# A change to a kernel

A Trainium2 kernel in Tile. Each change is traced through the code before it is run; then its result is given, and at the end why.

## The reference

~~~python
import numpy as np
def setup_inputs():
    batch, seq, dim = 16, 512, 1024
    num_heads = 16
    return {
        "x": np.random.randn(batch, seq, dim).astype(np.float32),
        "cos": np.random.randn(seq, dim // num_heads // 2).astype(np.float32),
        "sin": np.random.randn(seq, dim // num_heads // 2).astype(np.float32),
        "num_heads": num_heads,
    }
def reference(x: np.ndarray, cos: np.ndarray, sin: np.ndarray, num_heads: int) -> np.ndarray:
    batch, seq, dim = x.shape
    head_dim = dim // num_heads
    half_dim = head_dim // 2
    x = x.reshape(batch, seq, num_heads, head_dim)
    x1, x2 = x[..., :half_dim], x[..., half_dim:]
    cos = cos[None, :, None, :]
    sin = sin[None, :, None, :]
    rotated = np.concatenate([
        x1 * cos - x2 * sin,
        x1 * sin + x2 * cos
    ], axis=-1)
    return rotated.astype(np.float32)
import numpy as _np_drawn
_drawn = setup_inputs
def setup_inputs():
    _np_drawn.random.seed(119921227)
    return _drawn()
~~~

## The kernel

This version passes the check below.

~~~python
import dataclasses
from contextlib import ExitStack
import concourse.bass as bass
import concourse.tile as tile
from concourse import bass_utils, masks, mybir
from concourse._compat import with_exitstack
@with_exitstack
def kernel_body(
    ctx: ExitStack,
    tc: tile.TileContext,
    x: bass.AP,
    cos: bass.AP,
    sin: bass.AP,
    num_heads: int,
    out: bass.AP,
):
    nc = tc.nc
    P = nc.NUM_PARTITIONS
    batch, seq, dim = x.shape
    nh = num_heads
    hd = dim // nh
    half = hd // 2
    bf16 = mybir.dt.bfloat16
    f32 = mybir.dt.float32
    nb = 2
    nslabs = batch // nb
    rpp = nb * seq // P
    W = rpp * dim
    TP = seq // (2 * rpp)
    TS = P // TP
    TW = 2 * rpp * half
    out_flat = out.rearrange("b s h d -> b s (h d)")
    singles = ctx.enter_context(tc.tile_pool(name="singles", bufs=1))
    pairs = ctx.enter_context(tc.tile_pool(name="pairs", bufs=3))
    psum = ctx.enter_context(tc.tile_pool(
        name="psum", bufs=1, space=bass.MemoryType.PSUM))
    def view(t, offset, *dims):
        return dataclasses.replace(t, offset=t.offset + offset,
                                   ap=[t.ap[0], *[list(d) for d in dims]])
    places = [pairs.tile([P, 2 * W], f32, tag="pair", name="pair") for _ in range(3)]
    def here(s, n=1):
        return view(places[s // 2 % 3], s % 2 * W, (1, n * W))
    def there(t, s, n=1):
        return bass.AP(tensor=t.tensor, offset=t.offset + s // 2 * 2 * P * W + s % 2 * W,
                       ap=[[2 * W, P], [1, n * W]])
    def issue(out, in_):
        tc.keep_in_program_order(nc.sync.dma_start(out=out, in_=in_))
    def load(s, n=1, parts=slice(None)):
        issue(here(s, n)[parts], there(x, s, n)[parts])
    def store(s, n=1, parts=slice(None)):
        issue(there(out_flat, s, n)[parts], here(s, n)[parts])
    EVEN, ODD = slice(0, P, 2), slice(1, P, 2)
    blank = singles.tile([1, 3 * P], f32, tag="blank")
    nc.vector.memset(view(blank, 0, (1, P)), 0.0)
    for i, (t, src) in enumerate(((out_flat, None), (cos, 1), (sin, 2))):
        far = bass.AP(tensor=t.tensor, offset=t.offset, ap=[[P, 1], [1, P]])
        near = view(blank, i * P, (1, P))
        tc.keep_in_program_order(nc.scalar.dma_start(
            out=near if src else far, in_=far if src else near))
    load(0)
    cos_sb = singles.tile([P, TW], f32, tag="cos_sb")
    sin_sb = singles.tile([P, TW], f32, tag="sin_sb")
    for t, src in ((cos_sb, cos), (sin_sb, sin)):
        nc.vector.memset(t, 0.0)
        issue(t[::TS], bass.AP(
            tensor=src.tensor, offset=src.offset, ap=[[TW, TP], [1, TW]]))
    load(1)
    for s in (2, 4):
        load(s, 2)
    pick = singles.tile([P, 2 * P], bf16, tag="pick")
    nc.gpsimd.memset(pick, 0.0)
    for g in range(2):
        part = view(pick, g * P, (TP, P // TP), (1, TP))
        nc.gpsimd.affine_select(
            out=part, in_=part, compare_op=mybir.AluOpType.not_equal,
            fill=1.0 - 2.0 * g, base=0, pattern=[[0, P // TP], [-TS, TP]],
            channel_multiplier=1)
    tab1 = singles.tile([P, 2 * TW], bf16, tag="tab1")
    for i, t in enumerate((cos_sb, sin_sb)):
        nc.vector.tensor_copy(out=view(tab1, i * TW, (1, TW)), in_=t)
    accs, tabs = [], []
    for h in range(2):
        acc = psum.tile([P, 2 * rpp * hd], f32, tag=f"acc{h}", name="acc")
        for i in range(2):
            for f in range(2):
                nc.tensor.matmul(
                    view(acc, i * rpp * hd + f * half, (hd, rpp), (1, half)),
                    view(pick, i * f * P, (1, P)),
                    view(tab1, i * TW + h * rpp * half, (half, rpp), (1, half)),
                    start=True, stop=True)
        accs.append(acc)
        tabs.append(singles.tile([P, 2 * rpp * hd], bf16, tag=f"tab{h}", name="tab"))
    nc.vector.tensor_copy(out=tabs[0], in_=accs[0])
    passes = []
    for s in range(nslabs):
        r = 0
        for n in {0: (4, 4), nslabs - 1: (4, 2, 2)}.get(s, (rpp,)):
            passes.append((s, r, n))
            r += n
    def halves(u):
        s, r, n = u
        t = here(s).bitcast(bf16)
        return [view(t, (2 * r + i * n) * dim, (1, n * dim)) for i in range(2)]
    def cast(u):
        s, r, n = u
        copy(halves(u)[0], view(here(s), r * dim, (1, n * dim)))
    def copy(out, in_):
        tc.keep_in_program_order(nc.scalar.copy(out=out, in_=in_))
    for i, u in enumerate(passes):
        s, r, n = u
        if i == 0:
            cast(u)
            cast(passes[1])
            copy(tabs[1], accs[1])
            cast(passes[2])
        elif s > 0:
            for v in passes:
                if v[0] == s + 1:
                    cast(v)
        lo, up = halves(u)
        for t, a in ((up, 0), (lo, rpp * hd)):
            nc.vector.tensor_mul(
                out=t, in0=lo,
                in1=view(tabs[s % 2], a + r * hd, (hd, n), (0, nh), (1, hd)))
        nc.vector.tensor_add(
            out=up, in0=up, in1=view(lo, half, (hd, n * nh), (-half, 2), (1, half)))
        copy(view(here(s), r * dim, (1, n * dim)), up)
        if s == 1:
            for act in (store, load):
                for parts in (EVEN, ODD):
                    act(0 if act is store else 6, 2, parts)
        elif s % 2 and r + n == rpp:
            store(s - 1, 2)
_INS = ['x', 'cos', 'sin', 'num_heads']
_OUTS = [((16, 512, 16, 64), 'float32')]
_NUMBERS = {'num_heads': 16}
def kernel(**inputs):
    import numpy as _np
    import concourse.bacc as _bacc
    import concourse.tile as _tile
    from concourse import mybir as _mybir
    from concourse.bass_utils import run_bass_kernel_spmd as _run
    nc = _bacc.Bacc("TRN2", target_bir_lowering=False, num_devices=1)
    arrays, args = {}, []
    for name in _INS:
        if name in _NUMBERS:
            args.append(_NUMBERS[name])
            continue
        a = _np.ascontiguousarray(inputs[name])
        if a.dtype.kind in "iu":
            a = a.astype(_np.int64)
        arrays[f"in_{name}_dram"] = a
        args.append(nc.dram_tensor(f"in_{name}_dram", a.shape, _mybir.dt.from_np(a.dtype), kind="ExternalInput").ap())
    for i, (shape, dtype) in enumerate(_OUTS):
        dt = _mybir.dt.from_np(_np.dtype(dtype))
        args.append(nc.dram_tensor(f"out_{i}_dram", shape, dt, kind="ExternalOutput").ap())
    with _tile.TileContext(nc) as tc:
        kernel_body(tc, *args)
    r = _run(nc, [arrays], core_ids=[0])
    got = tuple(r.results[0][f"out_{i}_dram"] for i in range(len(_OUTS)))
    return got[0]
~~~

## The check

Each version is built for the chip and then run in the instruction-level simulator with its race detector on. The run must end, and the outputs must be finite and agree with the reference within bounds. A version can fail by a data race, a semaphore race, a deadlock, NaN or inf, wrong values, a read of memory that it has not written, or a refusal by the build. The simulator fills memory that was never written with NaN and refuses most reads of bytes that still belong to an earlier tile. Tile gives a tile its slot at its first write; tiles of one tag take their slots in the order in which the code first writes them, while other ready work may be reordered; a deadlock over slots is found when the kernel is built. The race detector takes semaphore waits and drains, with what follows from them, as order. Queue order serves between TensorE's matmuls and transposes, except in the row-tile case below; on another engine it does not order a compute instruction's write after an earlier compute instruction's read, whatever the distance. It also counts as data races, when nothing orders them, two engines on one PSUM bank and 32-partition quadrant, reads included; two matmuls from different row tiles of one tiling mode into one bank and quadrant; and two Pool instructions in which different Q7 cores both read or both write the same 16 partitions, the cores being counted from each operand's start partition. A wait on an engine's compute instruction covers its earlier compute instructions. Most reads of SBUF or PSUM bytes last written under another tensor's name are refused, padding included.

## Change 1, to the kernel above

~~~diff
--- before.py
+++ after.py
@@ -91,10 +91,11 @@
         accs.append(acc)
         tabs.append(singles.tile([P, 2 * rpp * hd], bf16, tag=f"tab{h}", name="tab"))
     nc.vector.tensor_copy(out=tabs[0], in_=accs[0])
+    LATE = 4
     passes = []
     for s in range(nslabs):
         r = 0
-        for n in {0: (4, 4), nslabs - 1: (4, 2, 2)}.get(s, (rpp,)):
+        for n in {0: (4, 4), 3: (LATE, rpp - LATE), nslabs - 1: (4, 2, 2)}.get(s, (rpp,)):
             passes.append((s, r, n))
             r += n
     def halves(u):
@@ -113,9 +114,9 @@
             cast(passes[1])
             copy(tabs[1], accs[1])
             cast(passes[2])
-        elif s > 0:
+        elif s > 0 and not r:
             for v in passes:
-                if v[0] == s + 1:
+                if v[0] == s + 1 and v != (3, 0, LATE):
                     cast(v)
         lo, up = halves(u)
         for t, a in ((up, 0), (lo, rpp * hd)):
@@ -124,7 +125,13 @@
                 in1=view(tabs[s % 2], a + r * hd, (hd, n), (0, nh), (1, hd)))
         nc.vector.tensor_add(
             out=up, in0=up, in1=view(lo, half, (hd, n * nh), (-half, 2), (1, half)))
-        copy(view(here(s), r * dim, (1, n * dim)), up)
+        if s == 1:
+            m = (n - 1) * dim
+            copy(view(here(s), 0, (1, m)), view(up, 0, (1, m)))
+            cast((3, 0, LATE))
+            copy(view(here(s), m, (1, dim)), view(up, m, (1, dim)))
+        else:
+            copy(view(here(s), r * dim, (1, n * dim)), up)
         if s == 1:
             for act in (store, load):
                 for parts in (EVEN, ODD):
~~~

### Trace

1. The diff, hunk by hunk.
- Hunk 1 adds `LATE = 4` and splits slab 3 into passes (3,0,4) and (3,4,4). It touches `passes` and the index ranges of `halves`, `cast` and the table view.
- Hunk 2 makes the look-ahead casts run only when `r` is 0 and skips the cast of (3,0,4) there.
- Hunk 3 splits the write-back copy of slab 1 into m elements and then `dim` elements, with `cast((3, 0, LATE))` between them. All three are ScalarE copies on tag `pair`. No PSUM bank, pool or explicit semaphore changes.

2. Constants. `nb`=2, `nslabs`=8, `rpp`=2·512/128=8, `W`=8192 fp32, `dim`=1024, `hd`=64, `half`=32. Slab s lives in `places[s // 2 % 3]` at offset `s % 2 * W`. Slabs 0,1 use place 0, slabs 2,3 place 1, slabs 4,5 place 2 and slabs 6,7 place 0 again. New `passes`: (0,0,4), (0,4,4), (1,0,8), (2,0,8), (3,0,4), (3,4,4), (4,0,8), (5,0,8), (6,0,8), (7,0,4), (7,4,2), (7,6,2). The first three entries are unchanged, so `passes[1]` and `passes[2]` name the same casts as before.

3. Is every pass cast exactly once, and before its compute?
- i=0 casts (0,0,4), (0,4,4), (1,0,8).
- i=1 has s=0: none.
- i=2 (s=1, r=0) casts (2,0,8) in the look-ahead, then (3,0,4) in the new branch.
- i=3 (s=2) loops over the slab-3 passes, skips (3,0,4) and casts (3,4,4).
- i=4 (3,0,4) casts (4,0,8).
- i=5 (3,4,4) has r=4, so `not r` is false and slab 4 is not cast again. A second cast would have read bf16 bytes as fp32; this guard prevents it.
- i=6, 7, 8 cast slab 5, slab 6 and the three slab-7 passes.
- i=9 to 11 find no slab 8.
Each of the twelve passes gets one cast, earlier in program order than its `tensor_mul`.

4. Byte ranges in slab 3, per partition, relative to `here(3)`. A row is 4096 bytes in fp32. `halves` gives bf16 offsets `(2 * r + i * n) * dim`.
- (3,0,4): `lo` is bf16 elements 0 to 4096, bytes 0 to 8192; `up` is bytes 8192 to 16384; the fp32 source is bytes 0 to 16384.
- (3,4,4): `lo` is bytes 16384 to 24576; `up` is bytes 24576 to 32768; the source is bytes 16384 to 32768.
The two passes are disjoint, so casting them at different times cannot disturb either. The table view for r=4 starts at `a + r * hd`: 256 to 512 for `up` and 768 to 1024 for `lo`, inside the 1024 elements of `tabs[1]`. Row 4 of slab 3 meets table row 4, as the reference needs.

5. Who writes slab 3 before the early cast reads it? `load(2, 2)` in `for s in (2, 4): load(s, 2)` writes all 2W elements of place 1 under the tile `pair`, before the loop. The cast at i=2 reads that tile on ScalarE, and Tile derives the read-after-write wait from the access history. The read is of written bytes under the same name.

6. The split write-back of slab 1 (r=0, n=8). `up` is bf16 elements 8192 to 16384, bytes 16384 to 32768. m = 7·1024 = 7168.
- Copy A writes fp32 elements 0 to 7168, bytes 0 to 28672, and reads `up` elements 0 to 7168, bytes 16384 to 30720.
- Copy B writes elements 7168 to 8192, bytes 28672 to 32768, and reads `up` elements 7168 to 8192, bytes 30720 to 32768.
Does A destroy what B reads? A stops writing at byte 28672, below 30720. B's source survives A.

7. Does either copy overwrite its own unread source? In A, output element k ends at byte 4k+4, and the next unread source element k+1 starts at 16384+2k+2. The write stays behind while 2k ≤ 16382, which holds for k below 7168. In B, with j = k−7168, the write ends at 28672+4j+4 and the next source starts at 30720+2j+2. The write stays behind while 2j ≤ 2046, true for j up to 1023, the last element. An ascending pass gives right values in both. How ScalarE treats overlapping operands the Trainium skill does not say.

8. Write after read on ScalarE. B writes bytes 28672 to 30720, which A reads as `up` elements 6144 to 7168. By the check's rule, queue order on ScalarE does not order a write after an earlier read, so a semaphore wait is needed. Both accesses are views of the tile `places[0]` with overlapping ranges. Tile tracks write-after-read from the tile's access history and generates the semaphores, and nothing here is inside `tile_critical`. `keep_in_program_order` in `copy` adds issue order; it is not counted on as the wait.

9. Could the instruction in between change that wait? The neighbours on ScalarE are A, then `cast((3, 0, LATE))`, then B. The cast touches place 1 only, so it shares no bytes with A or B. B's required tick is A's completion, and Tile emits a wait when that tick is ahead of what the engine has observed. The cast has no dependency on A, so it does not advance the observed tick past A, and the wait stays on B. Whether the builder drops same-engine write-after-read waits at some distance is not in the printed lines. The split itself also shows the one-instruction copy turned into two with a real overlap, which makes this the exposed access.

10. Stores. At s=1, `store(0, 2, EVEN/ODD)` reads place 0 after A and B in program order, then `load(6, 2, …)` refills it; the cast of slab 6 is at i=7. For slab 3, `r + n == rpp` is false at (3,0,4), where 4 ≠ 8, and true at (3,4,4), so `store(2, 2)` runs once, after both write-backs. `store(4, 2)` and `store(6, 2)` are unchanged. All eight slabs reach the output.

11. Deadlock and legality. ScalarE order follows program order, and every dependency points to an earlier instruction: the early cast needs only `load(2, 2)`, issued ahead of the stores on the sync queue. No cycle forms. No tile is added, so space is unchanged. The new operands are SBUF views with aligned starts, and 7168 elements is within the 64K free size in the Trainium skill, "ScalarE: Activation LUTs".

12. Weighing. Casts, ranges, table rows and stores close on printed lines, so wrong values, NaN and unwritten reads are not expected. The riskiest new access is `copy(view(here(s), m, (1, dim)), view(up, m, (1, dim)))`, which overwrites bytes 28672 to 30720 that copy A reads. It is closed by both being tracked views of one tile from `pairs.tile(..., tag="pair")`, for which Tile supplies the wait. A missing wait there would show as a data race, which is possible but not shown by the code. The version is forecast to pass.

Verdict before the run: it passes the check (chance of passing: 80 in 100).

### Result

The version passed the check.

## Why change 1 passed

A near version gave wrong values:

~~~text
output 0 (16, 512, 16, 64): relative error 3.559e-01 (under 2e-2 is asked for); farthest at (9, 50, 11, 21): 6.5 for -12.372306823730469
~~~

From that version to this one:

~~~diff
--- before.py
+++ after.py
@@ -115,5 +115,5 @@
             copy(tabs[1], accs[1])
             cast(passes[2])
-        elif s > 0:
+        elif s > 0 and not r:
             for v in passes:
                 if v[0] == s + 1 and v != (3, 0, LATE):
~~~

The weak point was the look-ahead cast, which works in place and must run once per pass. The rule comes from the code: `cast` reads a pass as fp32 and writes bf16 over its first half, so a repeat reads its own output.

Plain `elif s > 0` was safe in the kernel before the change. Only slabs 0 and 7 had several passes; `s > 0` excludes slab 0, and no slab 8 exists. Splitting slab 3 enters the branch twice, and `not r` shuts out (3,4,4).

Without it, (4,0,8) is cast twice. Bytes 0 to 16384 already hold bf16 pairs, so fp32 element k below 4096 reads as about bf16 element 2k+1: finite, but another element. Rows 0 to 3 of slab 4 go wrong; rows 4 to 7 still come from untouched fp32.

The message fits. Slabs 4 and 5 hold batches 8 to 11 at 16 rows per partition. Position (9, 50) is row 512+50 = 562, so partition 35, row 2, in slab 4. Half a slab of eight is 1/16 of the output; unrelated values there give about sqrt(2/16) = 0.354, against the reported 3.559e-01.

The split write-back holds because the first copy ends at byte 28672, below the second's source at 30720. On a chip: not run.

The trace in hindsight. Step 3 decided it: it counted one cast per pass and named `not r` at (3,4,4) as what stops a second cast of slab 4, which the near version's run confirms. Step 12 ranked the second write-back copy as riskiest instead of that guard. Steps 8 and 9 rested on unprinted builder behaviour, namely that Tile orders that copy after the earlier ScalarE read of bytes 28672 to 30720; the race detector raised nothing, which settles the doubt for this build. Step 7 left overlapping ScalarE operands open: the build accepted them and the simulator's values agreed, while the chip's behaviour is not run.

To carry over. When a change splits one loop trip into several, list every action keyed on the slab index alone and count how often it now runs; an in-place fp32-to-bf16 cast that runs twice gives finite wrong values.
